# A change to a kernel

A Trainium2 kernel in raw Bass. Each change is traced through the code before it is run; then its result is given, and at the end why.

## The inputs

From the reference program:

~~~python
D_MODEL = 1024
BATCH = 1
SEQ = 1024
DEPTH = 1
DEC_BATCH = 8
DEC_SEQ = 8
PAST_LEN = 4096
PAGE_SIZE = 128
ATTN_HEADS = 4
QK_DIM = 64
V_DIM = 2 * QK_DIM
ATTN_WIDTH = ATTN_HEADS * V_DIM
QK_COLS = ATTN_HEADS * 2 * QK_DIM
ROT_DIM = QK_DIM // 4
ROPE_THETA = 500000.0
Q_BLOCK = 128
RG_WIDTH = D_MODEL - ATTN_WIDTH
RG_BLOCKS = 8
RG_BLOCK_W = RG_WIDTH // RG_BLOCKS
RG_C = 8.0
CONV_WIDTH = 4
MIX_WIDTH = ATTN_WIDTH + RG_WIDTH
IN_WIDTH = 2 * QK_COLS + ATTN_WIDTH + 2 * RG_WIDTH
PEER_HEADS = 8
PEER_KEYS = 128
PEER_EXPERTS = PEER_KEYS * PEER_KEYS
PEER_TOPK = 16
PEER_QHALF = 128
PEER_BLOCK = 128
PLE_DIM = 256
LN_EPS = 1e-5
DEEPNORM_ALPHA = (2.0 * DEPTH) ** 0.25
DEEPNORM_BETA = (8.0 * DEPTH) ** -0.25
kernel_name = 'hybrid_diffattn_rglru_peer_step'
~~~

The reference program's inputs, by name, type and shape:

~~~text
x_prompt: float32 [1, 1024, 1024]
x_sample: float32 [8, 8, 1024]
p_prompt: float32 [1, 1, 1024, 256]
p_sample: float32 [1, 8, 8, 256]
cache_k: float32 [1, 320, 128, 4, 128]
cache_v: float32 [1, 320, 128, 4, 128]
state_h: float32 [1, 8, 512]
state_conv: float32 [1, 8, 3, 512]
page_table: int32 [8, 32]
w_in: float32 [1, 1024, 2560]
lambda_q1: float32 [1, 64]
lambda_k1: float32 [1, 64]
lambda_q2: float32 [1, 64]
lambda_k2: float32 [1, 64]
subln_g: float32 [1, 128]
conv_w: float32 [1, 4, 512]
conv_b: float32 [1, 512]
rg_wa: float32 [1, 8, 64, 64]
rg_ba: float32 [1, 512]
rg_wx: float32 [1, 8, 64, 64]
rg_bx: float32 [1, 512]
rg_lambda: float32 [1, 512]
w_out: float32 [1, 1024, 1024]
ln1_g: float32 [1, 1024]
ln1_b: float32 [1, 1024]
peer_wq: float32 [1, 1024, 2048]
peer_keys: float32 [1, 8, 2, 128, 128]
peer_u: float32 [1, 16384, 1024]
peer_v: float32 [1, 16384, 1024]
ln2_g: float32 [1, 1024]
ln2_b: float32 [1, 1024]
ple_w: float32 [1, 256, 1024]
ple_gate_w: float32 [1, 1024, 1024]
ple_gate_b: float32 [1, 1024]
~~~

## The kernel

This version passes the check below. Parts that the changes do not touch are left out, as marked.

~~~python
import math
from contextlib import ExitStack
import concourse.bass as bass
from concourse import mybir
F32 = mybir.dt.float32
I32 = mybir.dt.int32
U32 = mybir.dt.uint32
ALU = mybir.AluOpType
ACT = mybir.ActivationFunctionType
AX_X = mybir.AxisListType.X
P = 128
D = 1024
KC = D // P
SEQ = 1024
NT = SEQ // P
DB, DS = 8, 8
SR = DB * DS
# ... lines 18 to 26 left out
CW = 4
PH, PK, TOPK = 8, 128, 16
NGT = 4
NDT = NT - NGT
NR = 3
NSC = 3
GB = 32
PLE = 256
EPS = 1e-5
ALPHA = 2.0 ** 0.25
# ... lines 37 to 42 left out
        self.eng, self.sem, self.n = eng, sem, 0
    def add(self, ins):
        ins.then_inc(self.sem, 1)
        self.n += 1
# ... lines 47 to 56 left out
def program(nc, a, o):
# ... lines 58 to 64 left out
        def sem(name):
            sems.append(nc.alloc_semaphore(name=name))
            return sems[-1]
# ... lines 68 to 73 left out
    with top:
        sb, _, sem = maker(top)
        ident = sb("ident", [P, P])
# ... lines 77 to 90 left out
        wq = sb("wq", [P, KC, 2 * PH * PK])
# ... lines 92 to 99 left out
        with ExitStack() as c1:
            sb1, _, _ = maker(c1)
# ... lines 102 to 107 left out
            with ExitStack() as c2:
                sb2, _, sem2 = maker(c2)
# ... lines 110 to 125 left out
            sb1, _, sem1 = maker(c1)
# ... lines 127 to 141 left out
def constants(nc, a, maker, ident, nlam, g_row, causal, smask, cbase, hmask, sel, rgp, hba, sp4, rope, ahead):
    with ExitStack() as ctx:
        sb, ps, sem = maker(ctx)
# ... lines 145 to 158 left out
        with nc.Block() as block:
            @block.sync
            def _(sp):
# ... lines 162 to 174 left out
            def _(pool):
# ... lines 176 to 186 left out
            def _(pe):
# ... lines 188 to 192 left out
            def _(act):
# ... lines 194 to 200 left out
            def _(dve):
# ... lines 202 to 249 left out
def projection(nc, a, o, maker, ident, rgp, hba, sp4, rope, qTs, kTs, mixS, mixR, kT, qT, v_all,
               w_in, s_w, xrow, s_x, spare):
    with ExitStack() as ctx:
        sb, ps, sem = maker(ctx)
        wab = sb("wab", [P, 2, RC, P])
        xT = spare[:, D:2 * D].rearrange("p (k t) -> p k t", k=KC)
# ... lines 256 to 275 left out
        B = [ps(f"p_bank{n}") for n in range(8)]
        s_rg = sem("s_rg")
        s_zero = sem("s_zero")
        s_st = sem("s_st")
# ... lines 280 to 287 left out
        with nc.Block() as block:
            @block.sync
            def _(sp):
# ... lines 291 to 324 left out
            def _(pool):
# ... lines 326 to 331 left out
            def _(pe):
# ... lines 333 to 390 left out
                def states_out(src_x, src_h, G, n):
                    L = src_x.shape[3] - (CW - 1)
# ... lines 393 to 423 left out
            def _(act):
# ... lines 425 to 429 left out
                def rg_tail(t, R, L, dec_t):
                    G = R // L
# ... lines 432 to 497 left out
            def _(dve):
# ... lines 499 to 504 left out
                def rg_tail(t, R, L, dec_t, inp_t, hb_t, y_dst):
                    G = R // L
# ... lines 507 to 534 left out
                def conv(t, R, L, xr_t, carry):
                    G = R // L
# ... lines 537 to 613 left out
def prompt_attention(nc, maker, ident, nlam, g_row, causal, kT, qT, v_all, mixA, spare, ahead, zeros, gate_d, s_gz):
    with ExitStack() as ctx:
        sb, ps, sem = maker(ctx)
        NQ = 4
# ... lines 618 to 629 left out
        TB = [ps(f"a_t{n}") for n in range(2)]
        OB = [ps(f"a_o{n}") for n in range(2)]
# ... lines 632 to 638 left out
        def wait(eng, sm, value):
            if not isinstance(value, int) or value > 0:
                eng.wait_ge(sm, value)
# ... lines 642 to 649 left out
        with nc.Block() as block:
            @block.sync
            def _(sp):
# ... lines 653 to 659 left out
            def _(pool):
# ... lines 661 to 678 left out
            def _(pe):
                def scores(hd, i):
                    G = hd * NT + i
# ... lines 682 to 719 left out
            def _(act):
                def exps(hd, i):
                    G = hd * NT + i
# ... lines 723 to 728 left out
                def turned(hd, k):
                    wait(act, s["o"], hd * NT + k - 1)
                    for g, js in enumerate(blocks(k)):
                        act.wait_ge(s["t"], hd * NG + groups[k] - len(blocks(k)) + g + 1)
                        act.activation(wT[k % 2][:, 4 * g:4 * g + len(js), :],
                                       TB[g][:, 0:len(js) * P].rearrange("p (j q) -> p j q", q=P),
                                       ACT.Copy).then_inc(s["te"], 1)
# ... lines 736 to 756 left out
            def _(dve):
# ... lines 758 to 765 left out
                def join(hd, k):
# ... lines 767 to 771 left out
                    wait(dve, s["t"], hd * NG + groups[k - 2] if k > 1 else
# ... lines 773 to 800 left out
class LayerNorm:
# ... lines 802 to 808 left out
    def deviation(self, act, n, R):
        act.wait_ge(self.s_var, n + 1)
        act.activation(self.sd[0:R, 1:2], self.sd[0:R, 0:1], ACT.Sqrt).then_inc(self.s_sd, 1)
    def run(self, dve, ch, n, R, r):
        ch.sync()
        for h in range(2):
            ch.add(dve.bn_stats(self.st[0:R, h, :], r[0:R, h * 512:h * 512 + 512]))
        ch.sync()
        ch.add(dve.bn_aggr(self.mv[0:R, :], self.st[0:R, :, :]))
        ch.sync()
        dve.tensor_scalar(self.sd[0:R, 0:1], self.mv[0:R, 1:2], EPS, None, ALU.add).then_inc(self.s_var, 1)
        dve.wait_ge(self.s_sd, n + 1)
        ch.add(dve.reciprocal(self.sd[0:R, 2:3], self.sd[0:R, 1:2]))
        ch.sync()
        ch.add(dve.tensor_scalar(r[0:R, :], r[0:R, :], self.mv[0:R, 0:1], self.sd[0:R, 2:3],
                                 ALU.subtract, ALU.mult))
        ch.sync()
        ch.add(dve.tensor_tensor(r[0:R, :], r[0:R, :], self.g[0:R, :], ALU.mult))
        ch.sync()
        return dve.tensor_tensor(r[0:R, :], r[0:R, :], self.b[0:R, :], ALU.add)
# ... lines 829 to 834 left out
def prompt_mix(nc, a, maker, mixA, mixR, x1_d, w_out, g1, b1, s_wo, ahead):
    with ExitStack() as ctx:
        sb, ps, sem = maker(ctx)
        mc = [sb(f"mc{n}", [P, KC, P]) for n in range(2)]
        res = [sb(f"res{n}", [P, D]) for n in range(2)]
        B = [[ps(f"m_b{n}{h}") for h in range(2)] for n in range(2)]
        ln = LayerNorm(sb, sem, "ln1", g1, b1)
        s_res = [sem(f"s_m_res{n}") for n in range(2)]
        s_st = [sem(f"s_m_st{n}") for n in range(2)]
        names = ("c", "mm", "sum", "x1", "ch", "tick")
        s = {n: sem("s_m_" + n) for n in names}
        with nc.Block() as block:
            @block.sync
            def _(sp):
# ... lines 849 to 851 left out
                def store(g, n):
                    sp.wait_ge(s["x1"], 2 * g + n + 1)
                    sp.dma_start(rows(x1_d, (2 * g + n) * P, P), res[n][:]).then_inc(s_st[n], 16)
                    sp.wait_ge(s_st[n], 16 * g + 16)
# ... lines 856 to 868 left out
            def _(pool):
# ... lines 870 to 878 left out
            def _(pe):
                def tile(T, n):
                    pe.wait_ge(s["c"], T + 1)
                    if not isinstance(T, int):
                        pe.wait_ge(s["sum"], T - 1)
# ... lines 884 to 887 left out
            def _(act):
                pairs(act, lambda T, n: ln.deviation(act, T, P))
            @block.vector
            def _(dve):
                ch = Chain(dve, s["ch"])
                dve.wait_ge(s_wo, 16 * (KC + 2))
                with dve.Fori(0, NT // 2) as g:
                    for n in range(2):
                        dve.wait_ge(s_res[n], 16 * g + 16)
                        dve.wait_ge(s["mm"], 2 * g + n + 1)
                        for h in range(2):
                            part = res[n][:, h * 512:h * 512 + 512]
                            last = dve.scalar_tensor_tensor(out=part, in0=part, scalar=ALPHA, in1=B[n][h][:],
                                                            op0=ALU.mult, op1=ALU.add)
                            if h == 0:
                                ch.add(last)
                        last.then_inc(s["sum"], 1)
                        dve.wait_ge(s["sum"], 2 * g + n + 1)
                        ln.run(dve, ch, 2 * g + n, P, res[n]).then_inc(s["x1"], 1)
# ... lines 907 to 913 stand in the diff
    UN, NOH, NPB = 4, 2, 3
    NC = 4 * TOPK + (TOPK - 4) * 4
    NBAT = 2 * PH
    GP = 4
    NG = NPG // GP
    KEYS = PAST + DS
    HS = PH * SR // P
    NSTEP = NGT * PH + HS
    NPOS = NSTEP * TOPK
    with ExitStack() as ctx:
        sb, ps, sem = maker(ctx)
        def carver(flat):
            room = [0]
            def carve(shape):
                n = math.prod(shape[1:])
                part = flat[0:shape[0], room[0]:room[0] + n]
                room[0] += n
                if len(shape) == 2:
                    return part
                if len(shape) == 3:
                    return part.rearrange("p (a b) -> p a b", a=shape[1])
                return part.rearrange("p (a b c) -> p a b c", a=shape[1], b=shape[2])
            return carve
# ... lines 937 to 944 left out
        e_room = sb("e_room", [P, 4 * D])
        w_room = sb("w_room", [P, 8 * D])
# ... lines 947 to 961 left out
        ident2 = sb("ident2", [P, SR])
# ... lines 963 to 965 left out
        carve = carver(k_room)
        keysT = carve([P, 2 * PH, PK])
        qTt = [carve([P, 2, DT]) for n in range(2)]
        carve = carver(e_room)
# ... lines 970 to 976 left out
        carve = carver(wq[:].rearrange("p k n -> p (k n)")[:, 4 * D + NR * KC * 2 * PK:])
# ... lines 978 to 981 left out
        sc2, cand = carve([P, 2, PK]), carve([P, UN, NC])
# ... lines 983 to 989 left out
        carve = carver(w_room)
        pg = [carve([P, GP, AW]) for n in range(2)] + [
            u_room[:, NOH:, :].rearrange("p n d -> p (n d)").rearrange("p (g d) -> p g d", g=GP)]
        kTp = carve([P, H, GP * P])
        qst, kst = carve([P, H, H * DS]), carve([P, H, DS])
        wTs = carve([P, GP * H * DS])
        wTn = carve([DS, H * DS])
        vnew = carve([DS, AW])
        oP = carve([P, DB, VD])
        oS = oP[0:H * DS]
        w_out = w_room.rearrange("p (k n) -> p k n", k=KC)
        x1S = w_room[:, 0:KC * SR].rearrange("p (k t) -> p k t", k=KC)
        ln = LayerNorm(sb, sem, "ln1s", xb[0], facc0)
        room = wq[:].rearrange("p k n -> p (k n)")
        room = carver(room[:, 4 * D:])
        Ud = [room([P, D]) for n in range(NUD)]
        facc = [facc0, room([P, D])]
        UT = [room([P, KC, P]) for n in range(2)]
        G = [room([P, NDT, 4, P]) for n in range(2)]
        gA = [room([P, DT]) for n in range(2)]
        Vd = [w_room[:, n * D:(n + 1) * D] for n in range(NVD)]
        acc = k_room[:, 0:NDT * D].rearrange("p (m d) -> p m d", m=NDT)
# ... lines 1012 to 1023 stand in the diff
        TQ, AQ, OQ = B[2:4], B[4:6], (B[0:2], B[6:8])
        s_u = [sem(f"s_u{n}") for n in range(NU)]
        s_v = [sem(f"s_v{n}") for n in range(NV)]
        s_ud = [sem(f"s_ud{n}") for n in range(NUD)]
        s_vd = [sem(f"s_vd{n}") for n in range(NVD)]
        s_g = [sem(f"s_g{n}") for n in range(2)]
        s_gs = [sem(f"s_gs{n}") for n in range(NSC)]
        s_gst = [sem(f"s_gst{n}") for n in range(2)]
        s_xn = [sem(f"s_xn{n}") for n in range(2 * UN)]
# ... lines 1033 to 1040 stand in the diff
                 "fs", "wo", "mm", "sum", "nsq", "nsd", "on", "ot", "x1", "xg", "xst", "xs", "gb", "w2", "x2",
                 "xSt", "xSa", "xSd", "pp", "pT", "tp", "xT", "z", "l", "zr", "lr", "tg", "y",
                 "fold", "jp", "jT", "oh1", "oh2", "oh3", "sq", "gq", "ge", "dx", "xp", "xpa", "xpd",
                 "dT", "dTe", "dA", "dge", "dW", "dO", "dadd", "ufree", "vfree", "gg", "w")
        s = {n: sem("s_e_" + n) for n in names}
        def wait(eng, sm, value):
            if value > 0:
                eng.wait_ge(sm, value)
        def turned(bank, R):
            return bank[:].rearrange("p (c t) -> p c t", c=4)[:, :, 0:R]
        def tile_at(n):
            return NGT + n if n < NDT else n - NDT
        def load_xn(eng, n):
            eng.dma_start(xn[n], rows(x1_d, tile_at(n) * P, P)).then_inc(s_xn[n], 16)
        def x_turn_pe(pe, n):
            pe.wait_ge(s_xn[n], 16)
            for r, (bank, done) in enumerate(((B[0], "xTa"), (B[3], "xTd"))):
                wait(pe, s[done], n)
                for c in range(4):
                    k = 4 * r + c
                    last = pe.transpose(bank[:, c * P:c * P + P], xn[n][:, k * P:k * P + P], ident[:])
                last.then_inc(s["xt"], 1)
        def x_turn_act(act, n):
            i = n % UN
            act.wait_ge(s["xt"], 2 * n + 1)
            act.activation(x1T[n // UN][:, 0:4, i * P:i * P + P], turned(B[0], P), ACT.Copy).then_inc(s["xTa"], 1)
        def x_turn_dve(dve, n):
            i = n % UN
            dve.wait_ge(s["xt"], 2 * n + 2)
            dve.tensor_copy(x1T[n // UN][:, 4:8, i * P:i * P + P], turned(B[3], P)).then_inc(s["xTd"], 1)
        def keys_pe(pe, t):
            if t == 0:
                pe.wait_ge(s["kr"], 32)
            wait(pe, s["kte"], t - 1)
# ... lines 1075 to 1078 left out
        def keys_act(act, t):
            act.wait_ge(s["kt"], t + 1)
            act.activation(keysT[:, 4 * t:4 * t + 4, :], B[1 + t % 2][:].rearrange("p (c n) -> p c n", c=4),
                           ACT.Copy).then_inc(s["kte"], 1)
        def q_pe(pe, e, y):
# ... lines 1084 to 1090 left out
            if k == 0:
                wait(pe, s["qe"], 2 * (e - 1) + m + 1)
# ... lines 1093 to 1096 left out
        def q_act(act, e, m):
            act.wait_ge(s["q"], 2 * e + m + 1)
            wait(act, s["sc"], 2 * (e - 2) + 2)
            act.activation(qTt[e % 2][:, m, :], B[m][:], ACT.Copy).then_inc(s["qe"], 1)
# ... lines 1101 to 1115 left out
        def sample_q_act(act, b):
            act.wait_ge(s["qs"], UN * (b + 1))
            act.wait_ge(s["sc"], 2 * (NBAT - 2) + 2)
            act.activation(qTt[NBAT % 2][:, b, :], B[b][:], ACT.Copy).then_inc(s["qe"], 1)
        def score_pe(pe, e, r):
            pe.wait_ge(s["qe"], 2 * e + 2)
            wait(pe, s["sce"], 2 * e + r)
# ... lines 1123 to 1135 left out
        def score_act(act, e, r):
            R = P
            act.wait_ge(s["sc"], 2 * e + r + 1)
            wait(act, s["rk"], e - 1)
            act.activation(sc[e % 2][0:R, 2 * r:2 * r + 2, :, :].rearrange("p u m k -> p (u m k)"), B[2][0:R, :],
                           ACT.Copy).then_inc(s["sce"], 1)
# ... lines 1142 to 1170 left out
        def rank_place_dve(dve, ch, e):
# ... lines 1172 to 1175 left out
            wait(dve, s["ex"], e)
            dve.tensor_tensor(dts[0:R], ts[0:R], ts[0:R, :, 0:1].to_broadcast(shape), ALU.subtract).then_inc(s["dts"], 1)
# ... lines 1178 to 1189 left out
        def rank_index_dve(dve, ch, e, n):
# ... lines 1191 to 1197 left out
            dst = i12d[n][:, :, e // 2, :] if e < NBAT and e % 2 == 0 else i12[0:R, n]
# ... lines 1199 to 1209 left out
        def rank_gate_dve(dve, ch, e):
            R = P
            h, group = e // 2, e % 2
            if e == NBAT:
                dst, ids = gt_all[:, NGT, 0:UN, :], idx_all[:, NGT, 0:UN, :]
            elif group == 0:
                dst, ids = gd[:, :, h, :], idf[:]
            else:
                dst, ids = gt_all[:, 0:NGT, h, :], idx_all[:, 0:NGT, h, :]
# ... lines 1219 to 1507 left out
        def quad_act(act, q):
# ... lines 1509 to 1513 left out
            dst = gst[b % 2].rearrange("p (e t) -> p e t", t=GB)[:, :, 4 * n:4 * n + 4]
# ... lines 1515 to 1601 left out
        def refill(act, f):
            act.dma_start(ring[f % NR], head_of(a, (f + NR) % PH)).then_inc(s_wq[f % NR], 16)
# ... lines 1604 to 1667 left out
        def load_u(sp, c):
            wait(sp, s["dT"], 2 * (c - NUD) + 2)
            src = a["peer_u"].rearrange("(p c) d -> p c d", c=PK)[:, c, :]
            sp.dma_start(Ud[c % NUD], src).then_inc(s_ud[c % NUD], 16)
        def load_v(sp, c):
            wait(sp, s["dO"], 2 * NDT * (c // 4 - 1))
            src = a["peer_v"].rearrange("(p c) d -> p c d", c=PK)[:, c, :]
            sp.dma_start(Vd[c % NVD], src).then_inc(s_vd[c % NVD], 16)
        def load_g(sp, n):
            wait(sp, s["dW"], 4 * (n - 1))
# ... lines 1678 to 1681 left out
            dst = G[n % 2][:, NSC, :, :].rearrange("p c t -> p (c t)").rearrange("p (b c t) -> p b c t", c=4, t=GB)
            sp.dma_start(dst, src).then_inc(s_g[n % 2], 16)
            for m in range(NSC):
                if n == 0:
                    sp.wait_ge(s_gs[m], 16 * PH * TOPK)
                src = gate_d[m].rearrange("(p c) t -> p c t", c=PK)[:, 4 * n:4 * n + 4, :]
                sp.dma_start(G[n % 2][:, m, :, :], src).then_inc(s_g[n % 2], 16)
        def dense_turn_pe(pe, c):
            pe.wait_ge(s_ud[c % NUD], 16 * (c // NUD + 1))
            for r in range(2):
                wait(pe, s["dTe"], 2 * (c - 1) + r + 1)
# ... lines 1693 to 1696 left out
        def dense_turn_act(act, c):
            wait(act, s["dA"], c - 1)
            for r in range(2):
                act.wait_ge(s["dT"], 2 * c + r + 1)
                act.activation(UT[c % 2][:, 4 * r:4 * r + 4, :], TQ[r][:].rearrange("p (k e) -> p k e", k=4),
                               ACT.Copy).then_inc(s["dTe"], 1)
        def dense_meet_pe(pe, c):
            pe.wait_ge(s["dTe"], 2 * c + 2)
            wait(pe, s["dge"], c - 1)
# ... lines 1706 to 1708 left out
        def dense_gelu_act(act, c):
            wait(act, s["dW"], c - 1)
            act.wait_ge(s["dA"], c + 1)
            act.activation(gA[c % 2], AQ[c % 2][:, 0:DT], ACT.Gelu_apprx_tanh).then_inc(s["dge"], 1)
        def dense_gate_dve(dve, c):
            n = c // 4
            if c % 4 == 0:
                dve.wait_ge(s_g[n % 2], 16 * NDT * (n // 2 + 1))
                wait(dve, s["dO"], 2 * NDT * (n - 1))
            dve.wait_ge(s["dge"], c + 1)
# ... lines 1719 to 1723 left out
            dve.tensor_tensor(WT[n % 2][:, c % 4, at:].rearrange("p (b t) -> p b t", t=GB),
                              gA[c % 2][:, at:].rearrange("p (b t) -> p b t", t=GB), hot[:, :, c % 4, :],
                              ALU.mult).then_inc(s["dW"], 1)
        def dense_weigh_pe(pe, n, m):
            i = n * NDT + m
            if m == 0:
                pe.wait_ge(s["dW"], 4 * n + 4)
                for c in range(4 * n, 4 * n + 4):
                    pe.wait_ge(s_vd[c % NVD], 16 * (c // NVD + 1))
            for b in range(2):
                wait(pe, s["dadd"], 2 * (i - 2) + b + 1)
# ... lines 1735 to 1737 left out
                last.then_inc(s["dO"], 1)
        def dense_add_dve(dve, n, m):
            i = n * NDT + m
            for b in range(2):
                dve.wait_ge(s["dO"], 2 * i + b + 1)
                wait(dve, s["dadd"], 2 * (i - NDT) + b + 1)
                part = acc[:, m, b * 512:b * 512 + 512]
                if i < NDT:
# ... lines 1746 to 1751 stand in the diff
        def slot_pe(pe, x):
            if x + 1 < NCH:
                dense_turn_pe(pe, x + 1)
            if x < NCH:
                dense_meet_pe(pe, x)
            if weighed(x):
                dense_weigh_pe(pe, *weighed(x))
        def slot_act(act, x):
            if x + 1 < NCH:
                dense_turn_act(act, x + 1)
            if x < NCH:
                dense_gelu_act(act, x)
        def slot_dve(dve, x, p):
            if p == 0 and 0 <= x - 1 < NCH:
                dense_gate_dve(dve, x - 1)
            if p == 1 and weighed(x - 1):
                dense_add_dve(dve, *weighed(x - 1))
        def slot_sp(sp, x):
            if x + NUD < NCH:
                load_u(sp, x + NUD)
            if x % 4 in (1, 2) and 0 < x // 4 < NGR:
                for c in range(2):
                    load_v(sp, x // 4 * 4 + 2 * (x % 4 - 1) + c)
            if x % 4 == 1 and x // 4 + 1 < NGR:
                load_g(sp, x // 4 + 1)
        def gather_tile(k):
            return (k // PH, k % PH) if k < NGT * PH else (NGT, k - NGT * PH)
        def gather_pool(pool, x):
            if x < NPOS:
                t, h = gather_tile(x // TOPK)
                j = x % TOPK
                wait(pool, s["ufree"], x - NU + 1)
# ... lines 1784 to 1787 left out
            if 0 <= y < NPOS:
                t, h = gather_tile(y // TOPK)
                j = y % TOPK
                wait(pool, s["vfree"], y - NV + 1)
# ... lines 1792 to 1794 left out
        def meet_dve(dve, x):
            k, j = x // TOPK, x % TOPK
            t = k // PH
            if k % PH == 0 and j == 0:
                dve.wait_ge(s_xb[t % 2], 16 * (t // 2 + 1 + (t == NGT)))
            dve.wait_ge(s_u[x % NU], 16 * (x // NU + 1))
            dve.tensor_tensor_reduce(u[x % NU], u[x % NU], xb[t % 2][:], 1.0, 0.0, ALU.mult, ALU.add,
                                     act16[k % 2][:, j:j + 1]).then_inc(s["ufree"], 1)
        def gelu_act(act, k):
            wait(act, s["w"], k - 1)
            act.wait_ge(s["ufree"], TOPK * (k + 1))
            act.activation(gi[k % 2][:], act16[k % 2][:], ACT.Gelu_apprx_tanh).then_inc(s["gg"], 1)
        def gates_dve(dve, k):
            t, h = gather_tile(k)
            dve.wait_ge(s["gg"], k + 1)
            wait(dve, s["vfree"], TOPK * (k - 1))
            dve.tensor_tensor(w16[k % 2][:], gi[k % 2][:], gt_all[:, t, h, :], ALU.mult).then_inc(s["w"], 1)
            dve.wait_ge(s["w"], k + 1)
        def weigh_dve(dve, y):
            k, j = y // TOPK, y % TOPK
            t = k // PH
            w = w16[k % 2][:, j:j + 1]
            dst = facc[t % 2][:]
            dve.wait_ge(s_v[y % NV], 16 * (y // NV + 1))
            if k % PH == 0 and j == 0:
                wait(dve, s_fst[t % 2], 16 * (t // 2))
                dve.tensor_scalar(dst, v[y % NV], w, None, ALU.mult).then_inc(s["vfree"], 1)
            else:
                dve.wait_ge(s["vfree"], y)
                dve.scalar_tensor_tensor(out=dst, in0=v[y % NV], scalar=w, in1=dst,
                                         op0=ALU.mult, op1=ALU.add).then_inc(s["vfree"], 1)
        def load_x(sp, t):
            wait(sp, s["ufree"], TOPK * PH * (t - 1))
            if t < NGT:
                sp.dma_start(xb[t % 2][:], rows(x1_d, t * P, P)).then_inc(s_xb[t % 2], 16)
            else:
                for h in range(2):
                    sp.dma_start(xb[t % 2][h * SR:(h + 1) * SR, :], rows(x1_d, SEQ, SR)).then_inc(s_xb[t % 2], 16)
        def store_f(sp, t):
# ... lines 1834 to 1918 stand in the diff
                for b in range(2):
# ... lines 1920 to 1984 stand in the diff
                def rows_between(G):
                    if G == 1:
                        for n in range(2, UN):
                            load_xn(sp, n)
# ... lines 1989 to 2002 left out
                sp.dma_start(ln.g[0:SR, :], a["ln1_g"].to_broadcast([SR, D])).then_inc(s["xg"], 16)
                sp.dma_start(ln.b[0:SR, :], a["ln1_b"].to_broadcast([SR, D])).then_inc(s["xg"], 16)
# ... lines 2005 to 2013 left out
                sp.wait_ge(s["qs"], PH)
# ... lines 2015 to 2023 left out
            def _(pool):
# ... lines 2025 to 2029 left out
                for h in range(PH):
                    scatter_pool(pool, h)
            @block.tensor
            def _(pe):
# ... lines 2034 to 2036 left out
            def _(act):
# ... lines 2038 to 2041 left out
            def _(dve):
                ch = Chain(dve, s["ch"])
                dve.wait_ge(s["zero"], 2)
                ch.add(dve.tensor_tensor(ident2[:], ident[:, 0:SR], ident[:, SR:P], ALU.add))
                ch.add(dve.tensor_scalar(first[:], iota[:, 0:TOPK], float(TOPK), None, ALU.mult))
                ch.add(dve.tensor_scalar(first2[:], iota[:, 0:TOPK], 4.0, 48.0, ALU.mult, ALU.add))
                ch.sync()
                ch.add(dve.tensor_tensor(first[:], first[:], first2[:], ALU.min))
# ... lines 2050 to 2085 stand in the diff
                    gather_pool(pool, x)
# ... lines 2087 to 2147 stand in the diff
    "page_table": (1, DB * NPG), "w_in": (D, IN), "lambda_q1": (1, QK), "lambda_k1": (1, QK),
    "lambda_q2": (1, QK), "lambda_k2": (1, QK), "subln_g": (1, VD), "conv_w": (CW, RW), "conv_b": (1, RW),
    "rg_wa": (8, 64, 64), "rg_ba": (1, RW), "rg_wx": (8, 64, 64), "rg_bx": (1, RW), "rg_lambda": (1, RW),
    "w_out": (D, D), "ln1_g": (1, D), "ln1_b": (1, D), "peer_wq": (D, 2 * PH * PK),
    "peer_keys": (PH * 2 * PK, P), "peer_u": (PK * PK, D), "peer_v": (PK * PK, D),
    "ln2_g": (1, D), "ln2_b": (1, D), "ple_w": (PLE, D), "ple_gate_w": (D, D), "ple_gate_b": (1, D),
# ... lines 2154 to 2181 left out
    for name, shape, _ in _OUTS:
# ... lines 2183 to 2186 left out
~~~

## The check

Each version is built for the chip and then run in the instruction-level simulator with its race detector on. The run must end, and the outputs must be finite and agree with the reference within bounds. A version can fail by a data race, a semaphore race, a deadlock, NaN or inf, wrong values, a read of memory that it has not written, or a refusal by the build. The simulator fills memory that was never written with NaN and refuses most reads of bytes that still belong to an earlier tile. The race detector takes semaphore waits and drains, with what follows from them, as order. Queue order serves between TensorE's matmuls and transposes, except in the row-tile case below; on another engine it does not order a compute instruction's write after an earlier compute instruction's read, whatever the distance. It also counts as data races, when nothing orders them, two engines on one PSUM bank and 32-partition quadrant, reads included; two matmuls from different row tiles of one tiling mode into one bank and quadrant; and two Pool instructions in which different Q7 cores both read or both write the same 16 partitions, the cores being counted from each operand's start partition. A wait on an engine's compute instruction covers its earlier compute instructions. Most reads of SBUF or PSUM bytes last written under another tensor's name are refused, padding included.

## Change 1, to the kernel above

~~~diff
--- before.py
+++ after.py
@@ -907,7 +907,7 @@
                     ch.restart()
 def peer(nc, a, o, maker, ident, cbase, smask, hmask, sel, g_row, qTs, kTs, mixS, x1_d, ffn_d, gate_d, hot_d, s_gz, wq, ring, s_wq):
     NU, NV, NUD, NVD = 4, 8, 3, 8
-    LAG, WEIGH, SLOT = 7, 5, 4
+    LAG, WEIGH = 7, 5
     DT = NDT * P
     NCH = PK
     NGR = NCH // 4
@@ -1012,12 +1012,12 @@
         WT = [e_room[:, n * 4 * DT:(n + 1) * 4 * DT].rearrange("p (c t) -> p c t", c=4) for n in range(2)]
         wg = wq[:, :, 0:D]
         wp = wq[:, 0:2, D:2 * D]
-        g2, b2, gb = [wq[:, n, D:2 * D] for n in (2, 4, 7)]
-        x2T = wq[:, 5, D:2 * D].rearrange("p (k t) -> p k t", k=KC)
+        gb, b2, g2 = [wq[:, n, D:2 * D] for n in (2, 4, 7)]
         carve = carver(wq[:, 6, D:2 * D])
-        pr, prT = [carve([P, PLE]) for n in range(2)], carve([P, PLE // P, P])
-        x2 = [w_room[:, n * D:(n + 1) * D] for n in range(2)]
-        f = [w_room[:, n * D:(n + 1) * D] for n in range(2, 4)]
+        pr, prT = [carve([P, PLE]) for n in range(3)], carve([P, PLE // P, P])
+        x2 = [w_room[:, n * D:(n + 1) * D] for n in (0, 2, 4)]
+        f = [w_room[:, n * D:(n + 1) * D] for n in (1, 3, 5)]
+        x2T = [e_room[:, n * D:(n + 1) * D].rearrange("p (k t) -> p k t", k=KC) for n in range(2)]
         ln2 = LayerNorm(sb, sem, "ln2", g2, b2)
         B = [ps(f"e_b{n}") for n in range(8)]
         ACC, QB, TB, KB, SB_, OB = B[0:2], B[2], B[3], B[4:6], B[6], B[7]
@@ -1033,8 +1033,8 @@
         s_xb = [sem(f"s_xb{n}") for n in range(2)]
         s_fst = [sem(f"s_fst{n}") for n in range(2)]
         s_pg = [sem(f"s_pg{n}") for n in range(NPB)]
-        s_in = [sem(f"s_in{n}") for n in range(2)]
-        s_st = [sem(f"s_st{n}") for n in range(2)]
+        s_in = [sem(f"s_in{n}") for n in range(3)]
+        s_st = [sem(f"s_st{n}") for n in range(3)]
         names = ("kr", "kt", "kte", "zero", "const", "xt", "xTa", "xTd", "q", "qe", "qs", "sc", "sce", "rk",
                  "tk", "dts", "ex", "pt", "pgfree", "ktp", "ktpe", "S", "Se", "qst", "sn", "mx", "sx", "cj",
                  "wt", "wte", "wn", "wne", "vn", "O", "Oe", "ch", "tick", "atick", "ptick", "stick",
@@ -1746,6 +1746,10 @@
                     dve.tensor_copy(part, OQ[i % 2][b][:]).then_inc(s["dadd"], 1)
                 else:
                     dve.tensor_tensor(part, part, OQ[i % 2][b][:], ALU.add).then_inc(s["dadd"], 1)
+        def chunk_at(at):
+            return 3 * at // 13
+        def start_of(x):
+            return (13 * x + 2) // 3
         def weighed(x):
             n, m = (x - WEIGH) // 4, (x - WEIGH) % 4
             return (n, m) if 0 <= n < NGR and m < NDT else None
@@ -1834,85 +1838,113 @@
             sp.wait_ge(s["vfree"], TOPK * PH * (t + 1))
             sp.dma_start(rows(ffn_d, t * P, P), facc[t % 2][:]).then_inc(s_fst[t % 2], 16)
         PC = PLE // P
-        Z, L, XB = KB, [SB_, OB], [QB, TB]
-        ORDER = [t for t in range(NGT - 1)] + [t for t in range(NGT, NT - 1)] + [NGT - 1, NT - 1, NT]
+        Z, L, XB, PB = KB, [SB_, OB], [QB, TB], B[0]
+        ORDER = [t for t in range(NGT - 1)] + [t for t in range(NGT, NT)] + [NGT - 1, NT]
+        NQ = len(ORDER)
+        def rows_at(q):
+            return P if ORDER[q] < NT else SR
         def out_load(sp, q):
-            T, n = ORDER[q], q % 2
-            R = P if T < NT else SR
-            if T < NGT:
-                sp.wait_ge(s_fst[T % 2], 16 * (T // 2 + 1))
+            T, n = ORDER[q], q % 3
+            R = rows_at(q)
             src, at = (a["p_prompt"], T * P) if T < NT else (a["p_sample"], 0)
             sp.dma_start(x2[n][0:R, :], rows(x1_d, T * P, R)).then_inc(s_in[n], 16)
-            if T < NGT:
+            if T < NGT - 1:
+                sp.wait_ge(s_fst[T % 2], 16 * (T // 2 + 1))
                 sp.dma_start(f[n][0:R, :], rows(ffn_d, T * P, R)).then_inc(s_in[n], 16)
+            if q == 0:
+                sp.wait_ge(s["dW"], NCH)
             sp.dma_start(pr[n][0:R, :], rows(src, at, R)).then_inc(s_in[n], 16)
         def out_store(sp, q):
-            T, n = ORDER[q], q % 2
-            R = P if T < NT else SR
+            T, n = ORDER[q], q % 3
+            R = rows_at(q)
             dst, at = (o["y_prompt"], T * P) if T < NT else (o["y_sample"], 0)
             sp.wait_ge(s["y"], q + 1)
             sp.dma_start(rows(dst, at, R), f[n][0:R, :]).then_inc(s_st[n], 16)
-            sp.wait_ge(s_st[n], 16 * (q // 2 + 1))
+        def out_stored(sp, q):
+            sp.wait_ge(s_st[q % 3], 16 * (q // 3 + 1))
         def loaded(q):
-            return sum(48 if ORDER[p] < NGT else 32 for p in range(q % 2, q + 1, 2))
-        def out_turn_p_pe(pe, T, R):
-            n = T % 2
-            if T == 0:
+            return sum(48 if ORDER[p] < NGT - 1 else 32 for p in range(q % 3, q + 1, 3))
+        def out_turn_pe(pe, q):
+            R, n = rows_at(q), q % 3
+            if q == 0:
                 pe.wait_ge(s["dTe"], 2 * NCH)
-                pe.wait_ge(s["dge"], NCH)
-            pe.wait_ge(s_in[n], loaded(T))
-            pe.wait_ge(s["xT"], 2 * T)
-            for c in range(PC):
-                last = pe.transpose(XB[0][:, c * P:c * P + R], pr[n][0:R, c * P:c * P + P], ident[0:R, 0:R])
-            last.then_inc(s["pp"], 1)
-        def out_turn_pe(pe, T, R):
-            n = T % 2
-            pe.wait_ge(s["x2"], T + 1)
-            pe.wait_ge(s["pT"], T + 1)
+                pe.wait_ge(s["dO"], 2 * NDT * (NGR - 1))
+            pe.wait_ge(s["x2"], q + 1)
+            wait(pe, s["xT"], 2 * q)
             for h in range(2):
                 for c in range(4):
                     k = 4 * h + c
                     last = pe.transpose(XB[h][:, c * P:c * P + R], x2[n][0:R, k * P:k * P + P], ident[0:R, 0:R])
                 last.then_inc(s["tp"], 1)
-        def out_p_pe(pe, T, R):
-            if T == 0:
-                pe.wait_ge(s["w2"], 16 * 9)
+        def out_turn_act(act, q):
+            R = rows_at(q)
+            if q == 0:
+                act.wait_ge(s["dO"], 2 * NDT * (NGR - 1))
+            wait(act, s["z"], 2 * (q - 1))
+            for h in range(2):
+                act.wait_ge(s["tp"], 2 * q + h + 1)
+                act.activation(x2T[q % 2][:, 4 * h:4 * h + 4, 0:R], turned(XB[h], R), ACT.Copy).then_inc(s["xT"], 1)
+        def out_turn_p_pe(pe, q):
+            R, n = rows_at(q), q % 3
+            if q == 0:
                 pe.wait_ge(s["dadd"], 2 * NGR * NDT)
-            pe.wait_ge(s["pT"], T + 1)
-            pe.wait_ge(s["lr"], T)
+            pe.wait_ge(s_in[n], loaded(q))
+            wait(pe, s["pT"], q)
+            for c in range(PC):
+                last = pe.transpose(PB[:, c * P:c * P + R], pr[n][0:R, c * P:c * P + P], ident[0:R, 0:R])
+            last.then_inc(s["pp"], 1)
+        def out_turn_p_act(act, q):
+            R = rows_at(q)
+            act.wait_ge(s["pp"], q + 1)
+            wait(act, s["l"], q)
+            act.activation(prT[:, :, 0:R], PB[:, 0:PC * P].rearrange("p (c t) -> p c t", c=PC)[:, :, 0:R],
+                           ACT.Copy).then_inc(s["pT"], 1)
+        def out_p_pe(pe, q):
+            R = rows_at(q)
+            pe.wait_ge(s["pT"], q + 1)
+            wait(pe, s["lr"], q)
             for h in range(2):
                 for k in range(PC):
                     last = pe.matmul(L[h][0:R, :], prT[:, k, 0:R], wp[:, k, h * 512:h * 512 + 512],
                                      start=(k == 0), stop=(k == PC - 1))
             last.then_inc(s["l"], 1)
-        def out_z_pe(pe, T, R, h):
-            if h == 0:
-                pe.wait_ge(s["xT"], 2 * T + 2)
-                pe.wait_ge(s["zr"], T)
+        def out_z_pe(pe, q, h):
+            R = rows_at(q)
+            if q == 0 and h == 0:
+                pe.wait_ge(s["dge"], NCH)
+                pe.wait_ge(s["w2"], 16 * 9)
+            pe.wait_ge(s["xT"], 2 * q + 2)
+            wait(pe, s["zr"], 2 * (q - 1) + h + 1)
             for k in range(KC):
-                last = pe.matmul(Z[h][0:R, :], x2T[:, k, 0:R], wg[:, k, h * 512:h * 512 + 512],
+                last = pe.matmul(Z[h][0:R, :], x2T[q % 2][:, k, 0:R], wg[:, k, h * 512:h * 512 + 512],
                                  start=(k == 0), stop=(k == KC - 1))
             last.then_inc(s["z"], 1)
-        def out_turn_p_act(act, T, R):
-            act.wait_ge(s["pp"], T + 1)
-            act.activation(prT[:, :, 0:R], XB[0][:, 0:PC * P].rearrange("p (c t) -> p c t", c=PC)[:, :, 0:R],
-                           ACT.Copy).then_inc(s["pT"], 1)
-        def out_turn_act(act, T, R):
-            for h in range(2):
-                act.wait_ge(s["tp"], 2 * T + h + 1)
-                act.activation(x2T[:, 4 * h:4 * h + 4, 0:R], turned(XB[h], R), ACT.Copy).then_inc(s["xT"], 1)
-        def out_gate_act(act, T, R):
-            act.wait_ge(s["zr"], T + 1)
-            act.activation(f[T % 2][0:R], f[T % 2][0:R], ACT.Tanh, scale=0.5).then_inc(s["tg"], 1)
-        def out_norm_dve(dve, ch, T, R):
-            n = T % 2
-            if T == 0:
+        def out_sample_pe(pe):
+            pe.wait_ge(s["vfree"], NPOS)
+            pe.wait_ge(s["pT"], NQ - 1)
+            for b in range(2):
+                last = pe.matmul(ACC[b][0:SR, :], ident2[:], facc[NGT % 2][:, b * 512:b * 512 + 512],
+                                 start=True, stop=True)
+            last.then_inc(s["fs"], 1)
+        def out_gate_act(act, q):
+            R = rows_at(q)
+            act.wait_ge(s["zr"], 2 * q + 2)
+            act.activation(f[q % 3][0:R], f[q % 3][0:R], ACT.Tanh, scale=0.5).then_inc(s["tg"], 1)
+        def out_norm_dve(dve, ch, q):
+            R, n, T = rows_at(q), q % 3, ORDER[q]
+            if q == 0:
                 dve.wait_ge(s["gb"], 48)
-            dve.wait_ge(s_in[n], loaded(T))
-            t = ORDER[T]
-            if t < NT:
-                ch.add(dve.scalar_tensor_tensor(out=x2[n][0:R], in0=x2[n][0:R], scalar=ALPHA,
-                                                in1=f[n][0:R] if t < NGT else acc[:, t - NGT, :],
+            dve.wait_ge(s_in[n], loaded(q))
+            if T < NGT - 1:
+                other = f[n][0:R]
+            elif T == NGT - 1:
+                dve.wait_ge(s["vfree"], NGT * PH * TOPK)
+                other = facc[T % 2][:]
+            elif T < NT:
+                dve.wait_ge(s["dadd"], 2 * NGR * NDT)
+                other = acc[:, T - NGT, :]
+            if T < NT:
+                ch.add(dve.scalar_tensor_tensor(out=x2[n][0:R], in0=x2[n][0:R], scalar=ALPHA, in1=other,
                                                 op0=ALU.mult, op1=ALU.add))
             else:
                 dve.wait_ge(s["fs"], 1)
@@ -1920,65 +1952,26 @@
                     part = x2[n][0:R, b * 512:b * 512 + 512]
                     ch.add(dve.scalar_tensor_tensor(out=part, in0=part, scalar=ALPHA, in1=ACC[b][0:R, :],
                                                     op0=ALU.mult, op1=ALU.add))
-            ln2.run(dve, ch, T, R, x2[n]).then_inc(s["x2"], 1)
-        def out_bias_dve(dve, T, R):
-            dve.wait_ge(s["z"], 2 * T + 2)
-            for h in range(2):
-                last = dve.tensor_tensor(f[T % 2][0:R, h * 512:h * 512 + 512], Z[h][0:R, :],
-                                         gb[0:R, h * 512:h * 512 + 512], ALU.add)
-            last.then_inc(s["zr"], 1)
-        def out_gate_dve(dve, T, R):
-            n = T % 2
-            dve.wait_ge(s["tg"], T + 1)
-            dve.wait_ge(s["l"], T + 1)
+            ln2.run(dve, ch, q, R, x2[n]).then_inc(s["x2"], 1)
+        def out_bias_dve(dve, q, h):
+            R, n = rows_at(q), q % 3
+            if h == 0:
+                dve.wait_ge(s["x2"], q + 1)
+            dve.wait_ge(s["z"], 2 * q + h + 1)
+            dve.tensor_tensor(f[n][0:R, h * 512:h * 512 + 512], Z[h][0:R, :], gb[0:R, h * 512:h * 512 + 512],
+                              ALU.add).then_inc(s["zr"], 1)
+        def out_gate_dve(dve, q):
+            R, n = rows_at(q), q % 3
+            dve.wait_ge(s["tg"], q + 1)
+            dve.wait_ge(s["l"], q + 1)
             for h in range(2):
                 part = f[n][0:R, h * 512:h * 512 + 512]
                 last = dve.scalar_tensor_tensor(out=part, in0=part, scalar=1.0, in1=L[h][0:R, :],
                                                 op0=ALU.add, op1=ALU.mult)
             last.then_inc(s["lr"], 1)
-            dve.wait_ge(s["lr"], T + 1)
+            dve.wait_ge(s["lr"], q + 1)
             dve.scalar_tensor_tensor(out=f[n][0:R], in0=f[n][0:R], scalar=0.5, in1=x2[n][0:R],
                                      op0=ALU.mult, op1=ALU.add).then_inc(s["y"], 1)
-        def half_steps(h, j):
-            return 2 * h + j // 8 - 1, j % 8
-        def out_pe(pe):
-            def side(h, j):
-                T, at = half_steps(h, j)
-                if 0 <= T < NT:
-                    if at == 0:
-                        out_turn_p_pe(pe, T, P)
-                        out_turn_pe(pe, T, P)
-                    if at == 1:
-                        out_p_pe(pe, T, P)
-                    if at == 2:
-                        out_z_pe(pe, T, P, 0)
-                    if at == 5:
-                        out_z_pe(pe, T, P, 1)
-            return side
-        def out_act(act):
-            def side(h, j):
-                T, at = half_steps(h, j)
-                if at == 3 and T + 1 < NT:
-                    ln2.deviation(act, T + 1, P)
-                if 0 <= T < NT:
-                    if at == 0:
-                        out_turn_p_act(act, T, P)
-                        out_turn_act(act, T, P)
-                    if at == 6:
-                        out_gate_act(act, T, P)
-            return side
-        def out_dve(dve, ch):
-            def side(h, j):
-                T, at = half_steps(h, j)
-                if at == 3 and T + 1 < NT:
-                    out_norm_dve(dve, ch, T + 1, P)
-                if 0 <= T < NT:
-                    if at == 6:
-                        out_bias_dve(dve, T, P)
-                    if at == 7:
-                        out_gate_dve(dve, T, P)
-            return side
-        none = lambda h, j: None
         with nc.Block() as block:
             @block.sync
             def _(sp):
@@ -2050,36 +2043,40 @@
                 for x in range(SLOTS):
                     first_dve(dve, ch, x)
                 ch.restart()
-        END = (NPOS + TOPK + LAG + TOPK - 1) // TOPK
-        OUT_AT = (SLOT * (NCH + WEIGH + 1) - 1) // TOPK
+        END = NPOS + TOPK + LAG
+        LAST = NCH + WEIGH - 1
+        NORM_AT = {LAST - 3 + n: n for n in range(2)}
+        TAIL = start_of(LAST)
         with nc.Block() as block:
             @block.sync
             def _(sp):
                 for x in range(NCH):
                     slot_sp(sp, x)
                     for t in range(1, NGT):
-                        if x == (TOPK * PH * t + 12) // SLOT:
+                        if x == chunk_at(TOPK * PH * t + 12):
                             load_x(sp, t + 1)
-                        if x == (TOPK * (PH * t + 1) + 8) // SLOT:
+                        if x == chunk_at(TOPK * (PH * t + 1) + 8):
                             store_f(sp, t - 1)
-                sp.wait_ge(s["dW"], NCH)
-                sp.wait_ge(s["dO"], 2 * NGR * NDT)
+                sp.wait_ge(s["dO"], 2 * NDT * (NGR - 1))
                 out_load(sp, 0)
+                sp.dma_start(g2, a["ln2_g"].to_broadcast([P, D])).then_inc(s["gb"], 16)
+                sp.dma_start(b2, a["ln2_b"].to_broadcast([P, D])).then_inc(s["gb"], 16)
                 out_load(sp, 1)
-                for name, dst in (("ln2_g", g2), ("ln2_b", b2), ("ple_gate_b", gb)):
-                    sp.dma_start(dst, a[name].to_broadcast([P, D])).then_inc(s["gb"], 16)
                 sp.dma_start(wp, a["ple_w"].rearrange("(k p) n -> p k n", p=P)).then_inc(s["w2"], 16)
                 wv = a["ple_gate_w"].rearrange("(k p) n -> p k n", p=P)
                 for k in range(KC):
                     sp.dma_start(wg[:, k, :], wv[:, k, :]).then_inc(s["w2"], 16)
-                store_f(sp, NGT - 1)
-                for q in range(2, NT):
-                    out_store(sp, q - 2)
+                sp.dma_start(gb, a["ple_gate_b"].to_broadcast([P, D])).then_inc(s["gb"], 16)
+                sp.wait_ge(s["dO"], 2 * NDT * NGR)
+                out_load(sp, 2)
+                for q in range(3, NQ):
+                    out_store(sp, q - 3)
+                    out_stored(sp, q - 3)
                     out_load(sp, q)
-                out_store(sp, NT - 2)
-                out_load(sp, NT)
-                out_store(sp, NT - 1)
-                out_store(sp, NT)
+                for q in range(NQ - 3, NQ):
+                    out_store(sp, q)
+                for q in range(NQ - 3, NQ):
+                    out_stored(sp, q)
             @block.gpsimd
             def _(pool):
                 for x in range(NPOS + 12 + LAG):
@@ -2087,61 +2084,79 @@
             @block.tensor
             def _(pe):
                 dense_turn_pe(pe, 0)
-                out = out_pe(pe)
-                for k in range(END):
-                    for j in range(TOPK):
-                        at = TOPK * k + j
-                        if at % SLOT == 0:
-                            slot_pe(pe, at // SLOT)
-                        if k >= OUT_AT:
-                            out(k - OUT_AT, j)
-                pe.wait_ge(s["vfree"], NPOS)
-                for b in range(2):
-                    last = pe.matmul(ACC[b][0:SR, :], ident2[:], facc[NGT % 2][:, b * 512:b * 512 + 512],
-                                     start=True, stop=True)
-                last.then_inc(s["fs"], 1)
-                out_turn_p_pe(pe, NT, SR)
-                out_p_pe(pe, NT, SR)
-                out_turn_pe(pe, NT, SR)
-                out_z_pe(pe, NT, SR, 0)
-                out_z_pe(pe, NT, SR, 1)
+                for x in range(LAST):
+                    slot_pe(pe, x)
+                out_turn_pe(pe, 0)
+                slot_pe(pe, LAST)
+                out_z_pe(pe, 0, 0)
+                out_turn_p_pe(pe, 0)
+                for q in range(NQ):
+                    if q:
+                        out_z_pe(pe, q, 0)
+                    out_p_pe(pe, q)
+                    if q + 1 < NQ:
+                        out_turn_pe(pe, q + 1)
+                        out_turn_p_pe(pe, q + 1)
+                    if q == NQ - 3:
+                        out_sample_pe(pe)
+                    out_z_pe(pe, q, 1)
             @block.scalar
             def _(act):
                 dense_turn_act(act, 0)
-                out = out_act(act)
-                for k in range(END):
-                    for j in range(TOPK):
-                        at = TOPK * k + j
-                        if at % SLOT == 0:
-                            slot_act(act, at // SLOT)
-                            if j < SLOT and 1 <= k <= NSTEP:
-                                gelu_act(act, k - 1)
-                        if k >= OUT_AT:
-                            out(k - OUT_AT, j)
-                out_turn_p_act(act, NT, SR)
-                ln2.deviation(act, NT, SR)
-                out_turn_act(act, NT, SR)
-                out_gate_act(act, NT, SR)
+                for at in range(TAIL + 1):
+                    x = chunk_at(at)
+                    if at == start_of(x):
+                        slot_act(act, x)
+                        if x in NORM_AT:
+                            ln2.deviation(act, NORM_AT[x], P)
+                    if at % TOPK == 2 and 1 <= at // TOPK:
+                        gelu_act(act, at // TOPK - 1)
+                out_turn_act(act, 0)
+                out_turn_p_act(act, 0)
+                for k in range(TAIL // TOPK - (TAIL % TOPK < 2), NSTEP):
+                    gelu_act(act, k)
+                for q in range(NQ):
+                    if q + 1 < NQ:
+                        out_turn_act(act, q + 1)
+                        out_turn_p_act(act, q + 1)
+                    if q + 2 < NQ:
+                        ln2.deviation(act, q + 2, rows_at(q + 2))
+                    out_gate_act(act, q)
             @block.vector
             def _(dve):
                 ch = Chain(dve, s["ch"])
-                out = out_dve(dve, ch)
-                for k in range(END):
-                    for j in range(TOPK):
-                        x = TOPK * k + j
-                        if x < NPOS:
-                            meet_dve(dve, x)
-                        slot_dve(dve, x // SLOT, x % SLOT)
-                        y = x - TOPK - LAG
-                        if 0 <= y < NPOS:
-                            if y % TOPK == 0:
-                                gates_dve(dve, y // TOPK)
-                            weigh_dve(dve, y)
-                        if k >= OUT_AT:
-                            out(k - OUT_AT, j)
-                out_norm_dve(dve, ch, NT, SR)
-                out_bias_dve(dve, NT, SR)
-                out_gate_dve(dve, NT, SR)
+                def position(x):
+                    if x < NPOS:
+                        meet_dve(dve, x)
+                    y = x - TOPK - LAG
+                    if 0 <= y < NPOS:
+                        if y % TOPK == 0:
+                            gates_dve(dve, y // TOPK)
+                        weigh_dve(dve, y)
+                left = iter(range(TAIL + 1, END))
+                def positions(n):
+                    for x in [next(left, END) for _ in range(n)]:
+                        if x < END:
+                            position(x)
+                for at in range(TAIL + 1):
+                    x = chunk_at(at)
+                    if at == start_of(x) and x in NORM_AT:
+                        out_norm_dve(dve, ch, NORM_AT[x])
+                    slot_dve(dve, x, at - start_of(x))
+                    position(at)
+                for x in (LAST - 1, LAST):
+                    dense_add_dve(dve, *weighed(x))
+                positions(2)
+                for q in range(NQ):
+                    out_bias_dve(dve, q, 0)
+                    positions(2)
+                    if q + 2 < NQ:
+                        out_norm_dve(dve, ch, q + 2)
+                    positions(2)
+                    out_bias_dve(dve, q, 1)
+                    positions(1)
+                    out_gate_dve(dve, q)
+                    positions(1)
 _ROWS = {
     "x_prompt": (SEQ, D), "x_sample": (SR, D), "p_prompt": (SEQ, PLE), "p_sample": (SR, PLE),
     "cache_k": None, "cache_v": None, "state_h": (DB, RW), "state_conv": (DB * (CW - 1), RW),
~~~

### Trace

1. Diff in order.
   - `SLOT` goes.
   - `gb`/`g2` swap places in `wq`; `pr` becomes 3 tiles; `x2`, `f` become 3 each in `w_room`; `x2T` becomes 2 tiles in `e_room`.
   - `s_in`, `s_st` grow to 3.
   - `chunk_at`/`start_of` space 3 chunks per 13 positions.
   - The output helpers are rekeyed by q: `PB` is B0, `zr` counts twice per tile, tile 3 is read from `facc[1]`, `ORDER` changes.
   - The SP, PE, ACT and DVE loops of the last block are rewritten.

2. Constants. NCH=128, NDT=4, NGR=32, HS=4, NSTEP=36, NPOS=576, END=599, LAST=132. `start_of(132)` = 1718//3 = 572 = TAIL, and `chunk_at(572)` = 132. First starts are 0, 5, 9, 13, and `chunk_at` gives 0 up to 4, then 1 at 5, so the two agree. Slots have 4 or 5 positions, so p=0 and p=1 always occur, except in slot 132, which gets p=0 only. ORDER = 0,1,2,4,5,6,7,3,8; NQ=9.

3. Are all dense adds issued? `slot_dve` at p=1 adds `weighed(x-1)`, so the loop reaches x=131, adding `weighed(130)`=(31,1). `for x in (LAST - 1, LAST)` adds (31,2) and (31,3). The last gate, chunk 127, is at slot 128, position 555. Counts dW=128 and dadd=256 are reached.

4. `wq` layout in units of D: Ud 4–7, facc[1] 7–8, UT 8–10, G 10–14, gA 14–15. New places: gb 5–6, b2 9–10, g2 15–16, pr and prT 13–14 (768+256=1024, exact). wg takes the even rows, wp 1–2 and 3–4. None touches facc[1]. `out_load(sp, 0)` waits `s["dW"], NCH` before pr, and g2, b2, wp, wg, gb follow it on SP. dW 128 follows dge 128 and dA 128, so all reads of Ud, UT, G and gA have ended.

5. `w_room`: the last V group (124..127) sits in slots 4..7. Tiles 0 and 1 use slots 0..3, loaded after dO ≥ 248, when group 30 (slots 0..3) has been weighed. Tile 2 uses slots 4 and 5, after `2 * NDT * NGR` = 256. Both loads are ordered after the matmuls that read there.

6. `e_room`: x2T covers 0..2D, exactly WT[0], used last by group 30. `out_turn_act(0)` waits dO ≥ 248; group 31 uses WT[1]. For reuse, `wait(act, s["z"], 2 * (q - 1))`: q=2 needs z=2, both halves of tile 0. Closed.

7. Does SP block? Stores of 0,1,2 come at chunks 35, 64, 94. Store 0 needs vfree 128, weighed at position 150, chunk 34; store 1 needs position 278, chunk 64; store 2 position 406, chunk 93. U is already loaded to x+3 by then. `load_x` comes at 32, 61, 91, needing ufree 128, 256, 384, met by chunks 29, 58, 88, and well before positions 256, 384, 512. Writing facc[0] for t=4 needs s_fst[0] ≥ 32, given by store 2. No cycle.

8. The first norm, at position 559, waits gb ≥ 48, whose last DMA comes after wg. SP needs dO 248, that is PE slot 128. Item 123 there needs adds through item 121, done in DVE slot 127. dW=128 came at 555. SP's s_fst waits are satisfied. ACT reaches `ln2.deviation` at 559 after gelu 33 (at 546, ufree 544). Norm 1 at 564 meets ACT's 564, after gelu 34 at 562, which needs position 559. That position follows norm 0 on DVE but does not depend on norm 1.

9. Gelus: TAIL%16 = 12, so the remaining range is 35..35; gelu 34 was at 562. Gelu 35 needs ufree 576, position 575. DVE does 573 and 574, then `out_bias_dve(0,0)`, then 575. That bias needs z=1, which needs xT=2 from `out_turn_act(0)`, before gelu 35. ACT's `out_turn_p_act(0)` needs PE's dadd 256, issued by DVE before. gates 35 at position 583 falls in q=1, after gelu 35. The 26 leftover positions fit in 2+9·6=56.

10. Tail cycle, q=0: PE runs z(0,0), turn_p(0), p(0), turn(1), turn_p(1), z(0,1) without needing norm 2. ACT does turn 1, turn_p 1 (l ≥ 1), deviation 2, gate 0. DVE does bias half 0, norm 2, bias half 1, gate 0. At q=1: PE z(1,0) needs zr ≥ 1, p(1) needs lr ≥ 1, turn(2) needs x2 ≥ 3, all earlier on DVE. Norm 3 needs s_in[0]=48+32=80, after y ≥ 1. At q=6, norm 8 needs fs; PE's sample matmul needs vfree 576 (all weighed by q=3) and pT ≥ 8, which needs l ≥ 7 from p(6), issued before. At q=8 nothing is turned ahead. It closes.

11. PSUM. XB (B2, B3) was TQ: dTe 256, then xT ≥ 2q. Z (B4, B5) was AQ: dge 128, then zr per half. PB (B0) and L (B6, B7) were OQ: turn_p(0) waits dadd 256, and p(0) follows it on PE. prT over G[1] inherits the same order. The sample sums write B0 and B1 after pT ≥ 8, when ACT's last read of PB has ended. Can turn_p(8) overwrite B0 while DVE reads ACC? PE's `out_turn_pe(8)` precedes it and waits x2 ≥ 9, which follows norm 8. The Trainium skill (PSUM) says any two engines on one bank and quadrant collide, even reads; every handover here has a wait.

12. SBUF write after read on DVE: bias overwrites f[n], read by norm; `if h == 0: dve.wait_ge(s["x2"], q + 1)` orders it. For q ≥ 3 without an f load, norm's s_in wait follows `out_stored(q - 3)`. x2 and pr are reloaded after y of q−3, which follows xT, l and thus pp. prT reuse waits `s["l"], q`.

13. Removed `store_f(NGT - 1)`: tile 3 reads `facc[1]` after vfree ≥ 512; t=4 uses facc[0], so nothing overwrites it. `loaded` and `out_load` agree on `ORDER < NGT - 1`. Dense tiles wait dadd 256.

14. DMA semaphores: the Trainium skill (DMA) warns against two in-flight DMAs sharing one count. Each wait takes the full total, and the next load on a slot follows the consumers. s_fst[0] ≥ 16 was already met by DVE before t=2. s_st[n] holds one store per slot at a time.

15. Values: tanh at scale 0.5, then (tanh+1)·L·0.5 + x2, is unchanged; `deviation` is called in q order with R=64 for q=8. Two extra semaphores and no new PSUM are small growth. x1T's place is left out, but dA 128 precedes the loads.

16. Forecast: no fault found. The riskiest access is B0 shared by PB and ACC, closed by `pe.wait_ge(s["pT"], NQ - 1)` and x2 ≥ 9; a pass is expected.

Verdict before the run: it passes the check (chance of passing: 84 in 100).

### Result

The version passed the check. It also gave the right result on a Trainium2 chip.

## Why change 1 passed

A near version deadlocked:

~~~text
DeadlockException: Deadlock detected!
simulate(): machine quiescent with 26 timeline(s) still parked — deadlock:
  core 0 I-21763: parked on SemWait { wait: SyncWait { sync_type: semaphore, id: 226, ant_name: Some("s_e_y"), wait_mode: sem_ge_imm, wait_value: Some(7), wait_reg: None }, receive_overhead_ns: 0 }
  core 0 I-30763: parked on SemWait { wait: SyncWait { sync_type: semaphore, id: 218, ant_name: Some("s_e_pT"), wait_mode: sem_ge_imm, wait_value: Some(8), wait_reg: None }, receive_overhead_ns: 29 }
[cut]
~~~

From that version to this one:

~~~diff
--- before.py
+++ after.py
@@ -2095,9 +2095,9 @@
                         out_z_pe(pe, q, 0)
                     out_p_pe(pe, q)
-                    if q == NQ - 3:
-                        out_sample_pe(pe)
                     if q + 1 < NQ:
                         out_turn_pe(pe, q + 1)
                         out_turn_p_pe(pe, q + 1)
+                    if q == NQ - 3:
+                        out_sample_pe(pe)
                     out_z_pe(pe, q, 1)
             @block.scalar
~~~

The place most exposed to a deadlock is the PE tail loop at `q == NQ - 3`, that is q=6 with NQ=9. `out_sample_pe` waits `pe.wait_ge(s["pT"], NQ - 1)`, so pT must reach 8. ACT raises pT to 8 only in `out_turn_p_act(act, 7)`, after `act.wait_ge(s["pp"], q + 1)`, and pp=8 comes from `out_turn_p_pe(pe, 7)`.

In the passing order PE issues `out_p_pe(pe, 6)`, `out_turn_pe(pe, 7)` and `out_turn_p_pe(pe, 7)`, then the sample matmuls. pp=8 and l=7 therefore come from earlier PE work. vfree 576 is met by DVE's q=3 trip, and norm 8, which waits for fs, comes later on DVE.

The near version called `out_sample_pe` before the turns of tile 7. Only the transposes of p for seven tiles, 0 to 6, had then been issued, so pT stopped at 7. The message shows a wait on `s_e_pT` for 8, likely PE, and one on `s_e_y` for 7, likely SP in `out_store(sp, 6)`. Tile 6 cannot finish because `out_z_pe(pe, 6, 1)` stands behind the sample call.

The rule comes from the code and the message: an engine's wait must not depend on work behind it on the same queue.

The trace in hindsight. The forecast was right. Step 10 decided it, though incompletely: for pT ≥ 8 it gives "l ≥ 7 from p(6), issued before" but never names pp=8 from `out_turn_p_pe(pe, 7)`, the producer the near version had put behind the sample call.

Step 11 is false in "ACT's last read of PB has ended": pT=8 covers tile 7's read, and ACT reads PB once more for tile 8, giving pT=9. The order still holds, since tile 8's turns wait for x2 ≥ 9, as the step's next sentences say.

Step 15 rests on left-out lines for the place of x1T. The pass settles no printed doubt beyond the tail's progress and the shared B0.

To carry over. When a software-pipelined tail places a one-off block on an engine, count the increments its wait needs at that trip and check that every producer, through the other engines, starts from instructions ahead of it on that same queue.
